# A change to a kernel

A Trainium2 kernel in raw Bass. Each change is traced through the code before it is run; then its result is given, and at the end why.

## The inputs

From the reference program:

~~~python
D_MODEL = 1024
BATCH = 1
SEQ = 256
DEPTH = 1
GDN_HEADS = 4
GDN_HEAD_DIM = 128
MLSTM_HEADS = 4
MLSTM_HEAD_DIM = 128
GDN_W = GDN_HEADS * GDN_HEAD_DIM
MLSTM_W = MLSTM_HEADS * MLSTM_HEAD_DIM
CONV_WIDTH = 4
GDN_CHUNK = 64
MLSTM_CHUNK = 64
PROJ_SIZES = (3 * GDN_W, GDN_W, GDN_HEADS, GDN_HEADS,
              2 * MLSTM_W, MLSTM_W, MLSTM_W, MLSTM_HEADS, MLSTM_HEADS)
PROJ_DIM = sum(PROJ_SIZES)
MEM_TOKENS = 256
XA_HEADS = 4
XA_HEAD_DIM = D_MODEL // XA_HEADS
PEER_HEADS = 8
PEER_N_KEYS = 128
PEER_N_EXPERTS = PEER_N_KEYS * PEER_N_KEYS
PEER_TOPK = 16
PEER_HALF = 128
PEER_QUERY_DIM = 2 * PEER_HALF
PEER_BLOCK = 128
NORM_EPS = 1e-6
DEPTH_2 = 2
N_A_LAYERS = DEPTH_2 // 2
N_B_LAYERS = DEPTH_2 - N_A_LAYERS
DN_ALPHA = (2.0 * DEPTH_2) ** 0.25
DN_BETA = (8.0 * DEPTH_2) ** -0.25
LN_EPS = 1e-5
FFN_DIM = int(math.ceil(8 * D_MODEL / 3 / 256)) * 256
SGU_HIDDEN = 4 * D_MODEL
SGU_HALF = SGU_HIDDEN // 2
SGU_GROUPS = 8
SGU_GROUP_DIM = SGU_HALF // SGU_GROUPS
def setup_inputs(seed=0):
    out = dict(first_inputs(seed))
    for name, value in second_inputs(seed + 1).items():
        if name != "x":
            out[name + "_2"] = value
    return out
def setup_inputs(seed=0):
    import zlib
    import numpy as np
    out = dict(_drawn_inputs(seed))
    spreads = {}
    factors = {'norm_mix_w': 5.847,
     'gdn_norm_w': 8.0,
     'mlstm_i_bias': 23.307,
     'mlstm_norm_w': 54.413,
     'norm_xa_w': 8.0,
     'norm_mem_w': 8.0,
     'norm_ffn_w': 64.0,
     'norm_final_w': 24.575,
     'rel_table_2': 3.962,
     'sgu_ln_g_2': 8.0,
     'sgu_ln_b_2': 51.489,
     'sgu_b_s_2': 4.709,
     'cmp_b1_2': 24.497}
    for name, (base, spread) in spreads.items():
        noise = np.random.default_rng([zlib.crc32(name.encode()), seed]).standard_normal(out[name].shape)
        drawn = base * np.exp(spread * noise) if base else spread * noise
        out[name] = jnp.asarray(drawn.astype(out[name].dtype))
    for name, factor in factors.items():
        out[name] = (out[name] * factor).astype(out[name].dtype)
    return out
~~~

## The kernel

This version passes the check below. Parts that the changes do not touch are left out, as marked.

~~~python
from contextlib import ExitStack, contextmanager
import numpy as np
import concourse.bass as bass
from concourse import mybir
F32 = mybir.dt.float32
U32 = mybir.dt.uint32
F32R = mybir.dt.float32r
ALU = mybir.AluOpType
ACT = mybir.ActivationFunctionType
AX_X = mybir.AxisListType.X
P = 128
D = 1024
SEQ = 256
TILES = SEQ // P
DC = D // P
COLS = 256
SLOT = DC * COLS
RING = 3
BUFFERS = 3
# ... lines 20 to 22 left out
HEADS = 4
HD = 128
# ... lines 25 to 27 left out
PAIRS = HEADS * TILES
PEER_HEADS = 8
# ... lines 30 to 34 left out
SGU_HALF = 2048
SGU_GROUPS = 8
# ... lines 37 to 81 left out
class Signals:
    def __init__(self, nc, ctx, size):
        self.pools = [[ctx.enter_context(nc.semaphore(f"stage_{'even' if n == 0 else 'odd'}_{m}"))
                       for m in range(size)] for n in range(2)]
        self.stage = 0
        self.taken = 0
    def new(self):
        self.taken += 1
        return self.pools[self.stage % 2][self.taken - 1]
# ... lines 91 to 98 left out
    def __init__(self, ring, loaded, used):
        self.ring, self.loaded, self.used = ring, loaded, used
        self.segments = []
        self.count = 0
        self.issued = 0
        self.taken = 0
        self.hold = 1 << 30
    def take(self, n):
        self.taken += n
        return self.taken - n
# ... lines 109 to 115 left out
    def panel(self, g):
        return self.ring[:, g % RING, :].rearrange("p (c n) -> p c n", c=DC)
    def rows(self, g):
        return self.ring[:, g % RING, :].rearrange("p (r n) -> p r n", r=2)
# ... lines 120 to 124 left out
        dst = self.ring[:, r, :]
# ... lines 126 to 149 left out
    def __init__(self, k, ctx, name, shape):
        self.hi = k.sb(ctx, name + "_hi", shape, F32R)
        self.lo = k.sb(ctx, name + "_lo", shape, F32R)
    def at(self, *index):
        return self.hi[index], self.lo[index]
class Splitter:
    def __init__(self, k, ctx, g0):
        self.k, self.g0 = k, g0
        self.parts = k.split_parts
        if self.parts is None:
            self.parts = k.sb(ctx, "split_slots", [P, BUFFERS, 2, SLOT], F32R)
        self.begun = 1 if k.begun == g0 else 0
        self.high_done = k.sig.new()
        self.eaten = k.sig.new()
    def high(self, act, n, i=0, per=0):
        if n < self.begun:
            return
        g, b = self.g0 + n, n % BUFFERS
        act.wait_ge(self.k.w.loaded[g % RING], 16 * (g // RING + per // RING * i + 1))
        if n >= BUFFERS:
            act.wait_ge(self.eaten, n - BUFFERS + 1 + per * i)
        for half in range(2):
            p = slice(half * SLOT // 2, (half + 1) * SLOT // 2)
            act.activation(self.parts[:, b, 0, p], self.k.w.slot(g)[:, p], ACT.Copy).then_inc(self.high_done, 1)
    def low(self, dve, n, i=0, per=0):
# ... lines 175 to 183 left out
    def ready(self, pe, n, i=0, per=0):
        g = self.g0 + n
        pe.wait_ge(self.k.w.used[g % RING], g // RING + per // RING * i + 1)
    def panel(self, n):
        return [self.parts[:, n % BUFFERS, q, :].rearrange("p (c n) -> p c n", c=DC) for q in range(2)]
    def rows(self, n):
        return [self.parts[:, n % BUFFERS, q, :].rearrange("p (r n) -> p r n", r=2) for q in range(2)]
    def finished(self, engine, n, i=0, per=0):
        engine.wait_ge(self.eaten, n + 1 + per * i)
class Beginning:
    def __init__(self, k):
        self.k, self.g = k, k.w.taken
        k.begun = self.g
        self.high_done = k.sig.new()
    def highs(self, act):
        for half in range(2):
            self.high(act, half)
    def lows(self, dve):
        for half in range(2):
            self.low(dve, half)
    def high(self, act, half):
        k, p = self.k, slice(half * SLOT // 2, (half + 1) * SLOT // 2)
        act.wait_ge(k.w.loaded[self.g % RING], 16 * (self.g // RING + 1))
        act.activation(k.split_parts[:, 0, 0, p], k.w.slot(self.g)[:, p], ACT.Copy).then_inc(self.high_done, 1)
    def low(self, dve, half):
        k, p = self.k, slice(half * SLOT // 2, (half + 1) * SLOT // 2)
        dve.wait_ge(self.high_done, half + 1)
        ins = dve.tensor_tensor(k.split_parts[:, 0, 1, p], k.w.slot(self.g)[:, p], k.split_parts[:, 0, 0, p].bitcast(F32),
                                ALU.subtract)
        if half == 1:
            ins.then_inc(k.w.used[self.g % RING], 1)
def passes(pe, out, left, right, start, stop):
    (lh, ll), (rh, rl) = left, right
    pe.matmul(out, lh, rh, start=start, stop=False)
    pe.matmul(out, lh, rl, start=False, stop=False)
    return pe.matmul(out, ll, rh, start=False, stop=stop)
def split_high(act, dst, src, scale=1.0):
    return act.activation(dst, src, ACT.Copy, scale=scale)
def split_low(dve, dst, src, hi, scale=1.0):
    return dve.scalar_tensor_tensor(dst, src, scale, hi.bitcast(F32), ALU.mult, ALU.subtract)
class Program:
    def __init__(self, nc, ctx, a):
        self.nc, self.ctx, self.a = nc, ctx, a
# ... lines 227 to 229 left out
        self.sig = Signals(nc, ctx, 36)
        ring = self.sb(ctx, "ring", [P, RING, SLOT])
        loaded = [ctx.enter_context(nc.semaphore(f"slot_loaded_{r}")) for r in range(RING)]
        used = [ctx.enter_context(nc.semaphore(f"slot_used_{r}")) for r in range(RING)]
        self.w = Weights(ring, loaded, used)
        self.x = self.sb(ctx, "x_natural", [P, TILES, D])
        self.xT = Split(self, ctx, "x_transposed", [P, DC, SEQ])
# ... lines 237 to 239 left out
        self.eps = self.sb(ctx, "epsilons", [P, 2])
# ... lines 241 to 247 left out
        self.psum = ctx.enter_context(nc.psum_tensor("banks", [P, 8, 512], F32))
    def sb(self, ctx, name, shape, dt=F32):
        self.names[name] = self.names.get(name, 0) + 1
        if self.names[name] > 1:
            name = f"{name}_{self.names[name]}"
        return ctx.enter_context(self.nc.sbuf_tensor(name, shape, dt))
# ... lines 254 to 260 left out
    def stage(self):
        self.sig.next_stage()
        with self.nc.Block() as block:
            yield block
# ... lines 265 to 283 left out
def over_middle(ap, n):
    return ap.unsqueeze(1).broadcast_to([ap.shape[0], n, ap.shape[1]])
# ... lines 286 to 288 left out
        landed, zeroed = k.sig.new(), k.sig.new()
# ... lines 290 to 309 left out
def turn_chunks(pe, k, src, tile, ready, first=0, normed=None):
# ... lines 311 to 313 left out
        ins = pe.transpose(k.psum[:, first + 2 * tile + c // 4, c % 4 * P:(c % 4 + 1) * P], src[:, c * P:(c + 1) * P],
                           k.ident[:, :])
# ... lines 316 to 319 left out
        N = len(jobs)
        xn = [k.sb(ctx, f"normed_{n}", [P, TILES, D]) for n in range(N)]
        stat = k.sb(ctx, "row_stats", [P, 3, TILES * N])
        warm = k.sb(ctx, "unused_root", [P, 1])
        turned = [k.sb(ctx, f"normed_T_{n}", [P, 4, 4, P]) for n in range(N)]
        landed, squares, rooted, recip, normed, banks, weighted, high, written = (k.sig.new() for _ in range(9))
        begin = Beginning(k)
# ... lines 327 to 348 left out
            def low(b):
                dst = jobs[b // 4][1]
                dve.wait_ge(high, b + 1)
                split_low(dve, dst.lo[bank_part(b % 4)], turned[b // 4][:, b % 4, :, :], dst.hi[bank_part(b % 4)]
                          ).then_inc(written, 1)
# ... lines 354 to 380 left out
    def highs(act):
        for b in range(4):
            act.wait_ge(banks, b + 1)
            split_high(act, dst.hi[bank_part(b)], bank4(k, first + b)).then_inc(high, 1)
    def lows(dve):
        for b in range(4):
            dve.wait_ge(high, b + 1)
            split_low(dve, dst.lo[bank_part(b)], bank4(k, first + b), dst.hi[bank_part(b)]).then_inc(written, 1)
    return highs, lows
def split_banks(k, first, dst, banks, high, written):
    def highs(act):
        for b in range(4):
            act.wait_ge(banks, b + 1)
            split_high(act, dst.hi[:, 2 * b:2 * b + 2, :], bank2(k, first + b)).then_inc(high, 1)
    def lows(dve):
        for b in range(4):
            dve.wait_ge(high, b + 1)
            split_low(dve, dst.lo[:, 2 * b:2 * b + 2, :], bank2(k, first + b), dst.hi[:, 2 * b:2 * b + 2, :]
                      ).then_inc(written, 1)
    return highs, lows
def bank2(k, b):
    return k.psum[:, b, :].rearrange("p (a n) -> p a n", a=2)
def panels(k, items, small=None, along=None):
    g0 = k.w.take(len(items))
# ... lines 405 to 407 left out
        split = Splitter(k, ctx, g0)
# ... lines 409 to 478 left out
            def result(m):
                if m in by_act:
                    dve.wait_ge(act_read, by_act.index(m) + 1)
                else:
                    dve.wait_ge(dve_read, by_dve.index(m) + 1)
# ... lines 484 to 500 left out
def rows_product(k, aT, slots, finish, load=None):
    g0 = k.w.take(slots)
    with ExitStack() as ctx, k.stage() as block:
        split = Splitter(k, ctx, g0)
# ... lines 505 to 533 left out
def down(pe, k, aT, w, start, stop):
    for i in range(TILES):
        own = slice(i * P, (i + 1) * P)
        for half in range(2):
            cols = slice(half * 512, (half + 1) * 512)
            ins = passes(pe, k.psum[:, 2 * i + half, :], (aT[0][:, own], aT[1][:, own]), (w[0][:, cols], w[1][:, cols]),
                         start, stop)
    return ins
# ... lines 542 to 546 left out
        def take(dve):
            done(dve)
            for i in range(TILES):
                dve.tensor_tensor(dst[:, i, :], accumulated(k, i), dst[:, i, :], ALU.add).then_inc(added, 1)
# ... lines 551 to 566 left out
    def __init__(self, k, padded, out, items):
        self.k, self.padded, self.out, self.items = k, padded, out, items
    def begin(self):
        self.step, self.shaped = self.k.sig.new(), self.k.sig.new()
    def load(self, sp):
        pass
# ... lines 573 to 589 left out
    def act(self, act, m):
        item = m - 4
        if item not in self.items:
            return
        pair = self.items.index(item)
        part = self.out[:, 2 * pair:2 * pair + 2, :]
        act.wait_ge(self.step, 8 * (pair + 1))
        act.activation(part, part, ACT.Silu).then_inc(self.shaped, 1)
def normalise_and_gate(k, s):
    with ExitStack() as ctx, k.stage() as block:
        sq = k.sb(ctx, "qk_squares", [P, 8, SEQ])
# ... lines 601 to 604 left out
        squared, sums, rooted, vstep, scaled, gates_landed, expd, logs, cums, turned, copied, gstep = \
# ... lines 606 to 703 left out
        diag, low, up, rowexp, A, Y, W, X = (mats(n) for n in
            ("gc_diagonal", "decay_low", "decay_up", "row_exp", "A", "AtW", "inv_T", "inv"))
# ... lines 706 to 708 left out
        vs, ps, acts, pools, picked, multiplied, squared, Ys, updated = (k.sig.new() for _ in range(9))
# ... lines 710 to 869 left out
        diag, work = mats("row_diagonal"), mats("row_work")
# ... lines 871 to 954 left out
        landed, gated, gained = (k.sig.new() for _ in range(3))
# ... lines 956 to 1054 left out
        sq = k.sb(ctx, "output_squares", [P, 2 * PAIRS, HD])
        c = k.sb(ctx, "output_columns", [P, 4, 2 * PAIRS])
        vs, acts, normed, banks, high, written = (k.sig.new() for _ in range(6))
        highs, lows = split_turned(k, 0, dst, banks, high, written)
        begin = Beginning(k)
# ... lines 1060 to 1108 left out
    def __init__(self, k, ctx):
        self.table = k.sb(ctx, "relative_table", [33, NH])
        self.onehot = k.sb(ctx, "bucket_onehot", [33, DISTS])
        self.rows = k.sb(ctx, "bias_by_distance", [NH, DISTS])
class MixerState:
    def __init__(self, k, ctx):
        def sb(name, shape):
            return k.sb(ctx, name, shape)
# ... lines 1117 to 1161 left out
def attend_memory(k, qT, kT, v):
    DH = D // HEADS
    scale = DH ** -0.5
# ... lines 1165 to 1168 left out
        scored, maxed, negated, expd, recip, scaled, turned, copied, mixed, high, written = (k.sig.new() for _ in range(11))
        highs, lows = split_banks(k, 0, k.xT, mixed, high, written)
        begin = Beginning(k)
# ... lines 1172 to 1239 left out
    def __init__(self, k, ctx):
        with ExitStack() as early:
            self.splits = k.sb(early, "split_slots", [P, BUFFERS, 2, SLOT], F32R)
            k.sb(early, "first_blocks", [P, PICKS_AT * SEQ - 2 * BUFFERS * SLOT])
            self.picks = PickRoom(k, early)
        self.acts = k.sb(ctx, "expert_weights", [P, KEYS, SEQ])
# ... lines 1246 to 1248 left out
        def sb(name, *shape, dt=F32):
            return k.sb(ctx, name, [P, *shape], dt)
# ... lines 1251 to 1265 left out
        self.gate = sb("picked_gates", TILES, PICKS)
        self.col = sb("gate_sums", 2, TILES * PEER_HEADS)
class ExpertTiles:
    def __init__(self, k, ctx, g0):
        self.k, self.g0 = k, g0
        self.tables = [k.a["peer_u"], k.a["peer_v"][0].rearrange("(i j) d -> j i d", j=KEYS)]
        self.sixths = k.w.ring[:, :, :].rearrange("p r (f n) -> p (r f) n", f=2)
        self.hi = k.sb(ctx, "expert_hi", [P, 2, D], F32R)
        self.lo = k.sb(ctx, "expert_lo", [P, 2, D], F32R)
        self.high_done, self.low_done, self.eaten = (k.sig.new() for _ in range(3))
        self.first = 2 * ((g0 + PEER_HEADS) % RING)
# ... lines 1277 to 1281 left out
        own = slice(half * D // 2, (half + 1) * D // 2)
        return self.hi[:, n % 2, own], self.lo[:, n % 2, own]
    def load(self, sp, n):
        if n < 6:
            last = self.g0 + PEER_HEADS - RING + n // 2
            sp.wait_ge(self.k.w.used[last % RING], last // RING + 1)
        else:
            sp.wait_ge(self.low_done, 2 * (n - 6) + 2)
        src = self.tables[n // KEYS][n % KEYS, :, :]
        sp.dma_start(self.sixths[:, self.place(n), :], src).then_inc(self.k.expert_landed[n % 6], 16)
    def high(self, act, n, half):
        if half == 0:
            act.wait_ge(self.k.expert_landed[n % 6], 16 * (n // 6 + 1))
        if n >= 2:
            act.wait_ge(self.eaten, 2 * (n - 2) + half + 1)
        split_high(act, self.halves(n, half)[0], self.landing(n, half)).then_inc(self.high_done, 1)
    def low(self, dve, n, half):
        dve.wait_ge(self.high_done, 2 * n + half + 1)
        hi, lo = self.halves(n, half)
        split_low(dve, lo, self.landing(n, half), hi).then_inc(self.low_done, 1)
DEPTH = 42
FILL_FROM = 2
GROUP = 4
# ... lines 1305 to 1312 left out
def pick_and_run_experts(k, room):
    g0 = k.w.take(PEER_HEADS)
    with ExitStack() as ctx, k.stage() as block:
        split = Splitter(k, ctx, g0)
# ... lines 1317 to 1339 left out
        def _(pe):
# ... lines 1341 to 1361 left out
            def u_products(m):
                if m >= 2:
                    pe.wait_ge(gelus, m - 1)
                for half in range(2):
                    pe.wait_ge(tiles.low_done, 2 * m + half + 1)
                    hi, lo = (part.rearrange("p (c n) -> p c n", c=DC // 2) for part in tiles.halves(m, half))
                    for c in range(DC // 2):
                        at = half * DC // 2 + c
# ... lines 1370 to 1372 left out
            def turn_picks():
                pe.wait_ge(reduced, PEER_HEADS)
                for i in range(TILES):
                    for s in range(2):
                        at = (2 * s + i) * P
# ... lines 1378 to 1391 left out
            def v_products(m):
# ... lines 1393 to 1396 left out
                for half in range(2):
                    pe.wait_ge(tiles.low_done, 2 * n + half + 1)
                    hi, lo = tiles.halves(n, half)
                    for i in range(TILES):
                        own = slice(i * P, (i + 1) * P)
# ... lines 1402 to 1481 left out
        def _(pool):
# ... lines 1483 to 1485 left out
            for h in range(PEER_HEADS):
                pool.wait_ge(hits, h + 1)
                part = r.hit[h % 2][:, :, :, :]
# ... lines 1489 to 1494 left out
        def _(dve):
            done = [0]
            lows = [0]
# ... lines 1498 to 1501 left out
            def step(ins):
# ... lines 1503 to 1558 left out
            def gate_block(m):
                seen = GROUP * scattered_before(m)
                dve.wait_ge(gelus, m + 1)
                own = acts[:, m, 0:seen]
                dve.tensor_tensor(own, gelu[:, m % 2, 0:seen], own, ALU.mult).then_inc(gated, 1)
            def multiply(g, done_blocks):
# ... lines 1565 to 1567 left out
                own = acts[:, 0:done_blocks, GROUP * g:GROUP * (g + 1)]
# ... lines 1569 to 1621 left out
def final_norm(k):
    with ExitStack() as ctx, k.stage() as block:
        gain = k.sb(ctx, "final_gain", [P, D])
        sq = k.sb(ctx, "final_squares", [P, TILES, D])
        stat = k.sb(ctx, "final_stats", [P, 3, TILES])
        banks, high, written, normed = (k.sig.new() for _ in range(4))
        highs, lows = split_turned(k, 4, k.xT, banks, high, written)
        begin = Beginning(k)
        landed, squares, rooted, vs = (k.sig.new() for _ in range(4))
        @block.sync
        def _(sp):
            sp.dma_start(gain[:, :], k.a["norm_final_w"].partition_broadcast(P)).then_inc(landed, 16)
# ... lines 1634 to 1639 left out
        def _(act):
            for i in range(TILES):
                act.activation(sq[:, i, :], k.x[:, i, :], ACT.Square, accum_out=stat[:, 0, i:i + 1]).then_inc(squares, 1)
            act.wait_ge(squares, TILES)
            act.activation(stat[:, 1, :], stat[:, 0, :], ACT.Sqrt, bias=k.eps[:, 0:1], scale=1.0 / D).then_inc(rooted, 1)
# ... lines 1645 to 1647 left out
        def _(dve):
            link = linker(dve, vs)
            dve.wait_ge(rooted, 1)
            link(dve.reciprocal(stat[:, 2, :], stat[:, 1, :]))
            dve.wait_ge(landed, 16)
            for i in range(TILES):
                for n in range(2):
                    part = k.x[:, i, n * D // 2:(n + 1) * D // 2]
                    dve.scalar_tensor_tensor(part, part, stat[:, 2, i:i + 1], gain[:, n * D // 2:(n + 1) * D // 2],
                                             ALU.mult, ALU.mult).then_inc(normed, 1)
# ... lines 1658 to 1660 left out
def load_gains(k, sp, gains, landed, which):
    layer, n = divmod(which, 3)
    sp.dma_start(gains[:, 0, :], k.a["ln_g_2"][layer, n].partition_broadcast(P)).then_inc(landed, 16)
    sp.dma_start(gains[:, 1, :], k.a["ln_b_2"][layer, n].partition_broadcast(P)).then_inc(landed, 16)
def post_norm(k, gains, last=False):
    with ExitStack() as ctx, k.stage() as block:
        sq = k.sb(ctx, "centred_squares", [P, TILES, D])
        stat = k.sb(ctx, "norm_stats", [P, 7, TILES])
        summed, negated, squared, rooted, recip, shift, scaled, gained, normed, banks, high, written = \
            (k.sig.new() for _ in range(12))
        highs, lows = split_turned(k, 4, k.xT, banks, high, written)
        begin = None if last else Beginning(k)
        halves = [slice(n * D // 2, (n + 1) * D // 2) for n in range(2)]
        @block.sync
        def _(sp):
            k.stream(sp)
            if last:
                for i in range(TILES):
                    sp.wait_ge(normed, 2 * i + 2)
# ... lines 1680 to 1682 left out
        def _(dve):
            def mean(i):
                dve.scalar_tensor_tensor(k.x[:, i, :], k.x[:, i, :], DN_ALPHA, accumulated(k, i), ALU.mult, ALU.add,
                                         accum_out=stat[:, 0, i:i + 1]).then_inc(summed, 1)
                dve.wait_ge(summed, i + 1)
                dve.tensor_scalar(stat[:, 1, i:i + 1], stat[:, 0, i:i + 1], -1.0 / D, None, ALU.mult).then_inc(negated, 1)
            def scale(i):
                dve.wait_ge(rooted, i + 1)
                dve.reciprocal(stat[:, 4, i:i + 1], stat[:, 3, i:i + 1]).then_inc(recip, 1)
                dve.wait_ge(recip, i + 1)
                dve.tensor_tensor(stat[:, 5, i:i + 1], stat[:, 1, i:i + 1], stat[:, 4, i:i + 1], ALU.mult).then_inc(shift, 1)
            def gain(i):
                dve.wait_ge(scaled, i + 1)
                dve.tensor_tensor(k.x[:, i, :], sq[:, i, :], gains[:, 0, :], ALU.mult).then_inc(gained, 1)
            def bias(i):
                dve.wait_ge(gained, i + 1)
                for cols in halves:
                    dve.tensor_tensor(k.x[:, i, cols], k.x[:, i, cols], gains[:, 1, cols], ALU.add).then_inc(normed, 1)
# ... lines 1701 to 1714 left out
        def _(act):
            def squares(i):
                act.wait_ge(negated, i + 1)
                act.activation(sq[:, i, :], k.x[:, i, :], ACT.Square, bias=stat[:, 1, i:i + 1],
                               accum_out=stat[:, 2, i:i + 1]).then_inc(squared, 1)
                act.wait_ge(squared, i + 1)
                act.activation(stat[:, 3, i:i + 1], stat[:, 2, i:i + 1], ACT.Sqrt, bias=k.eps[:, 1:2],
                               scale=1.0 / D).then_inc(rooted, 1)
            def scaling(i):
                act.wait_ge(shift, i + 1)
                act.activation(sq[:, i, :], k.x[:, i, :], ACT.Identity, bias=stat[:, 5, i:i + 1],
                               scale=stat[:, 4, i:i + 1]).then_inc(scaled, 1)
# ... lines 1727 to 1737 left out
        def _(pe):
            if not last:
                for i in range(TILES):
                    turn_chunks(pe, k, k.x[:, i, :], i, banks, 4, normed)
        k.idle_pool(block)
def swiglu(k, gains, which, final=False):
    UNITS = FFN_DIM // COLS
# ... lines 1745 to 1747 left out
    assert UNITS == 1 + TURN * turns and PER % RING == 0 and PER % BUFFERS == 0
    g0 = k.w.take(3 * UNITS)
    with ExitStack() as ctx, k.stage() as block:
        split = Splitter(k, ctx, g0)
        act_out = k.sb(ctx, "silu", [P, 2, 2, SEQ])
        hidden = Split(k, ctx, "hidden", [P, 2, 2, SEQ])
        gains_landed, silus, gated, highs, lows = (k.sig.new() for _ in range(5))
        def first(u, n):
# ... lines 1756 to 1759 left out
        def _(sp):
            load_gains(k, sp, gains, gains_landed, which)
            k.stream(sp)
            sp.wait_ge(gains_landed, 32)
        def up(pe, u, i):
            for n in range(2):
                if u >= 2:
                    pe.wait_ge((silus, gated)[n], u - 1 + TURN * i)
                split.ready(pe, first(u, n), i, PER)
                wh, wl = split.panel(first(u, n))
                for j in range(2):
                    own = slice(j * P, (j + 1) * P)
                    for c in range(DC):
                        ins = passes(pe, k.psum[:, 4 + 2 * (u % 2) + n, j * SEQ:(j + 1) * SEQ],
                                     (wh[:, c, own], wl[:, c, own]), k.xT.at(slice(0, P), c), c == 0, c == DC - 1)
                ins.then_inc(split.eaten, 1)
        def down_unit(pe, u, i):
            split.ready(pe, last(u), i, PER)
            wh, wl = split.rows(last(u))
            pe.wait_ge(lows, u + 1 + TURN * i)
            for r in range(2):
                ins = down(pe, k, hidden.at(slice(0, P), u % 2, r), (wh[:, r, :], wl[:, r, :]), u == 0 and r == 0,
                           u == UNITS - 1 and r == 1)
            ins.then_inc(split.eaten, 1)
# ... lines 1784 to 1798 left out
        def _(act):
            def silu(u, i):
                split.finished(act, first(u, 0), i, PER)
                if u >= 2:
                    act.wait_ge(gated, u - 1 + TURN * i)
                act.activation(act_out[:, u % 2, :, :], bank2(k, 4 + 2 * (u % 2)), ACT.Silu).then_inc(silus, 1)
            def high(u, i):
                act.wait_ge(gated, u + 1 + TURN * i)
                if u >= 2:
                    split.finished(act, last(u - 2), i, PER)
                split_high(act, hidden.hi[:, u % 2, :, :], act_out[:, u % 2, :, :]).then_inc(highs, 1)
            def unit(u, i):
                split.high(act, first(u, 0) + 1, i, PER)
                split.high(act, first(u, 0) + 2, i, PER)
                silu(u, i)
                split.high(act, first(u, 0) + 3, i, PER)
                high(u, i)
            split.high(act, 0)
            split.high(act, 1)
            split.high(act, 2)
            silu(0, 0)
            high(0, 0)
            run(act, unit)
        @block.vector
        def _(dve):
            def gate(u, i):
                split.finished(dve, first(u, 1), i, PER)
                dve.wait_ge(silus, u + 1 + TURN * i)
                if u >= 2:
                    dve.wait_ge(lows, u - 1 + TURN * i)
                out = act_out[:, u % 2, :, :]
                dve.scalar_tensor_tensor(out, out, 0.5, bank2(k, 5 + 2 * (u % 2)), ALU.mult, ALU.mult).then_inc(gated, 1)
            def low(u, i):
                dve.wait_ge(highs, u + 1 + TURN * i)
                split_low(dve, hidden.lo[:, u % 2, :, :], act_out[:, u % 2, :, :], hidden.hi[:, u % 2, :, :]).then_inc(lows, 1)
            def unit(u, i):
                split.low(dve, first(u, 0) + 1, i, PER)
                split.low(dve, first(u, 0) + 2, i, PER)
                split.low(dve, first(u, 0) + 3, i, PER)
                gate(u, i)
                low(u, i)
            split.low(dve, 0)
            split.low(dve, 1)
            split.low(dve, 2)
            gate(0, 0)
            low(0, 0)
# ... lines 1845 to 1970 stand in the diff
        self.k_win = k.sb(ctx, "k_win_T", [P, KVG, SEQ])
        self.v_sel = k.sb(ctx, "v_sel", [P, TILES, KVG * HDIM])
        self.v_win = k.sb(ctx, "v_win", [P, TILES, KVG * HDIM])
        self.k_cmp = k.sb(ctx, "k_cmp_T", [P, KVG, 16])
        self.v_cmp = k.sb(ctx, "v_cmp", [16, KVG, HDIM])
        self.bias = k.sb(ctx, "position_bias", [P, NH, BIAS_W])
def shared_kv(k, s):
    with ExitStack() as ctx:
        raw = [k.sb(ctx, f"kv_T_{n}", [P, 2, SEQ]) for n in range(4)]
        panels(k, [("T", k.xT, raw[0][:, :, :], None, 1.0), ("T", k.xT, raw[1][:, :, :], None, 1.0),
                   ("T", k.xT, raw[2][:, :, :], None, 1.0), ("N", k.xT, s.v_sel[:, :, :], None, 1.0),
                   ("T", k.xT, raw[3][:, :, :], None, 1.0), ("N", k.xT, s.v_win[:, :, :], None, 1.0)])
        compress(k, s, raw)
def compress(k, s, raw):
    J = CMP_LEN // 2
    g0 = k.w.take(4)
    GN = KVG * NCMP
    with ExitStack() as ctx, k.stage() as block:
        two = [k.sb(ctx, f"token_pairs_{n}", [P, KVG, SEQ]) for n in range(2)]
        blocks = [k.sb(ctx, f"cmp_blocks_{n}", [P, J, KVG, NCMP]) for n in range(2)]
        sums = k.sb(ctx, "cmp_hidden_sums", [GN, 2, COLS])
        hid = k.sb(ctx, "cmp_hidden", [P, 2, 2, GN])
        pe_cols = k.sb(ctx, "cmp_pe_columns", [P, 2 * J])
        w2 = k.sb(ctx, "cmp_w2", [P, 2, 2, HDIM])
        landed, paired, blocked, summed, turned, gelud, outs, copied = (k.sig.new() for _ in range(8))
        half = [slice(0, HDIM), slice(HDIM, P)]
        @block.sync
        def _(sp):
            sp.dma_start(pe_cols[:, :], k.a["cmp_pe_2"]).then_inc(landed, 16)
            sp.dma_start(w2[:, :, :, :], k.a["cmp_w2_2"].rearrange("s (c p) d -> p s c d", p=P)).then_inc(landed, 16)
            k.stream(sp)
            sp.wait_ge(k.bias_stored, 16)
            view = bass.AP(k.a["bias_rows"].tensor, SEQ // 2 - 1, [[NH * DISTS - 1, P], [DISTS, NH], [1, BIAS_W]])
            sp.dma_start(s.bias[:, :, :], view).then_inc(k.bias_spread, 16)
        @block.vector
        def _(dve):
            for n in range(2):
                for g in range(KVG):
                    src = raw[n][half[g % 2], g // 2, :]
                    dve.tensor_copy(two[n][half[0], g, :], src).then_inc(paired, 1)
                    dve.tensor_copy(two[n][half[1], g, 0:SEQ - 1], src[:, 1:SEQ]).then_inc(paired, 1)
            dve.wait_ge(paired, 4 * KVG)
            dve.wait_ge(landed, 32)
            for n in range(2):
# ... lines 2015 to 2018 left out
            for which, dst in ((2, s.k_sel), (3, s.k_win)):
                for g in range(KVG):
                    for h in range(2):
                        dve.tensor_copy(dst[half[h], g, :], raw[which][half[g % 2], g // 2, :]).then_inc(copied, 1)
# ... lines 2023 to 2030 left out
        def _(pe):
            pe.wait_ge(landed, 32)
            for n in range(2):
                pe.wait_ge(blocked, n + 1)
                for q in range(2):
                    use_slot(pe, k, g0 + 2 * n + q)
                for j in range(J):
                    w = k.w.panel(g0 + 2 * n + j // DC)
                    ins = pe.matmul(k.psum[0:GN, n, 0:COLS], blocks[n][:, j, :, :].rearrange("p g n -> p (g n)"),
                                    w[:, j % DC, :], start=(j == 0), stop=(j == J - 1))
                    if j % DC == DC - 1:
                        ins.then_inc(k.w.used[(g0 + 2 * n + j // DC) % RING], 1)
            for n in range(2):
                pe.wait_ge(summed, n + 1)
# ... lines 2045 to 2060 left out
        def _(act):
            for n in range(2):
                used_slot(act, k, g0 + 2 * n + 1)
                act.activation(sums[:, n, :], k.psum[0:GN, n, 0:COLS], ACT.Copy).then_inc(summed, 1)
            for n in range(2):
                act.wait_ge(turned, n + 1)
                for c in range(2):
                    act.activation(hid[:, n, c, :], k.psum[:, 2 + n, c * GN:(c + 1) * GN], ACT.Gelu,
                                   bias=k.cols[:, COL_B1 + 2 * n + c:COL_B1 + 2 * n + c + 1]).then_inc(gelud, 1)
        k.idle_pool(block)
def sparse_attention(k, s, gains):
    with ExitStack() as ctx:
        qT = k.sb(ctx, "nsa_q_T", [P, DC, SEQ])
        gates = k.sb(ctx, "nsa_gates", [P, TILES, 3 * NH])
        view = k.a["nsa_gates_w"]
        panels(k, [("T", k.xT, qT[:, 2 * n:2 * n + 2, :], None, HDIM ** -0.5) for n in range(4)],
# ... lines 2077 to 2080 left out
def attend(k, s, qT, gates):
    A, B = SEQ // 2, SEQ
    with ExitStack() as ctx, k.stage() as block:
        masks = k.sb(ctx, "cmp_masks", [P, 2, 16])
        first = [k.sb(ctx, f"scores_first_{b}", [P, 2, A]) for b in range(3)]
# ... lines 2086 to 2091 left out
        landed, scored, biased, negmax, expd, vs, weighed, turned, copied, outs, high, written = \
            (k.sig.new() for _ in range(12))
        begin = Beginning(k)
        def parts(h):
            return h // 4, slice((h % 2) * HDIM, (h % 2 + 1) * HDIM)
        @block.sync
        def _(sp):
            lo = C_MISC * P + 16
            sp.dma_start(masks[:, :, :], k.a["constants"][:, lo:lo + 32].rearrange("p (i n) -> p i n", i=2)).then_inc(landed, 16)
            k.stream(sp)
        def scores(pe, h):
            g, p = parts(h)
            bank = 2 * (h % 2)
            if h >= 2:
                pe.wait_ge(biased, 3 * (h - 1))
# ... lines 2107 to 2125 left out
        def mix(pe, h):
# ... lines 2127 to 2151 left out
        def total(dve, h):
            b = h % 3
            dve.wait_ge(vs, 5 * h + 1)
            dve.tensor_reduce(c[b][:, 1, :, 0], cs[b][:, :, 0:NCMP], AX_X, ALU.add).then_inc(vs, 1)
# ... lines 2156 to 2158 left out
        def inverse(dve, h):
            dve.wait_ge(vs, 5 * h + 3)
            dve.reciprocal(flat(h, 2), flat(h, 1)).then_inc(vs, 1)
        def gate(dve, h):
            dve.wait_ge(vs, 5 * h + 4)
            weight = c[h % 3][:, 2, :, :]
            dve.tensor_tensor(weight, weight, gates[:, :, 3 * h:3 * h + 3], ALU.mult).then_inc(vs, 1)
# ... lines 2166 to 2222 left out
        def _(act):
            def exps(h):
                b = h % 3
                for i, scored_of, done in ((1, second, 1), (0, first, 2)):
                    act.wait_ge(negmax, 3 * h + done)
                    for branch in range(2):
                        act.activation(scored_of[b][:, branch, :], scored_of[b][:, branch, :], ACT.Exp,
                                       bias=c[b][:, 0, i, branch + 1:branch + 2], accum_out=c[b][:, 1, i, branch + 1:branch + 2])
# ... lines 2231 to 2255 left out
def second_block(k):
    with ExitStack() as ctx:
        gains = k.sb(ctx, "norm_gain_bias", [P, 2, D])
# ... lines 2259 to 2267 left out
        swiglu(k, gains, 5, final=True)
def slots_of(packed, first=0):
# ... lines 2270 to 2314 left out
def mixer(k):
    a = k.a
    with ExitStack() as ctx:
        s = MixerState(k, ctx)
        bias = PositionBias(k, ctx)
# ... lines 2320 to 2343 left out
        with ExitStack() as inner:
            inner.enter_context(k.lasting_splits())
            mixed = k.sb(inner, "mixed", [P, TILES, D])
# ... lines 2347 to 2359 left out
def parameter_columns(inputs):
    rows = [inputs[n][0].reshape(-1, P) for n in ("norm_mix_w", "norm_xa_w", "norm_mem_w", "norm_ffn_w")]
# ... lines 2362 to 2365 left out
    return np.concatenate(rows, axis=0).T
# ... lines 2367 to 2387 left out
~~~

## The check

Each version is built for the chip and then run in the instruction-level simulator with its race detector on. The run must end, and the outputs must be finite and agree with the reference within bounds. A version can fail by a data race, a semaphore race, a deadlock, NaN or inf, wrong values, a read of memory that it has not written, or a refusal by the build. The simulator fills memory that was never written with NaN and refuses most reads of bytes that still belong to an earlier tile.

## Change 1, to the kernel above

~~~diff
--- before.py
+++ after.py
@@ -1845,126 +1845,179 @@
             run(dve, unit)
         k.idle_pool(block)
     post_norm(k, gains, final)
+GATED = SGU_HALF // COLS
+FIRST_MIX = GATED + 4
 def spatial_gating(k, gains):
-    with ExitStack() as ctx:
+    a = k.a
+    slots = 2 * GATED + SGU_GROUPS
+    g0 = k.w.take(slots)
+    with ExitStack() as ctx, k.stage() as block:
+        split = Splitter(k, ctx, g0)
         mixedT = Split(k, ctx, "sgu_mixed_T", [P, 16, SEQ])
-        with ExitStack() as inner:
-            gatedT = k.sb(inner, "sgu_u_T", [P, 16, SEQ])
-            v = k.sb(inner, "sgu_v", [P, TILES, SGU_HALF])
-            gb = k.sb(inner, "sgu_gain_bias", [P, 2, SGU_HALF])
-            panels(k, [("N", k.xT, v[:, :, n * COLS:(n + 1) * COLS], ACT.Gelu, 1.0) for n in range(8)]
-                   + [("T", k.xT, gatedT[:, 2 * n:2 * n + 2, :], ACT.Gelu, 1.0) for n in range(8)],
-                   along=GateNorm(k, inner, v, gb, mixedT))
-            mix_tokens(k, v, gatedT, mixedT, gb)
-        rows_product(k, mixedT, 8, left_in_banks, (gains, 1))
-    post_norm(k, gains)
-class GateNorm:
-    def __init__(self, k, ctx, v, gb, unused):
-        self.k, self.v, self.gb = k, v, gb
-        self.sq = unused.hi[:, 0:SGU_HALF // SEQ, :].rearrange("p c t -> p (c t)")
-        self.stat = k.sb(ctx, "sgu_stats", [P, 6, TILES])
-        self.first = SGU_HALF // COLS + 1
-    def begin(self):
-        (self.landed, self.summed, self.negated, self.squared, self.rooted, self.recip, self.shift, self.scaled,
-         self.gained, self.normed) = (self.k.sig.new() for _ in range(10))
-    def load(self, sp):
-        for n, name in enumerate(("sgu_ln_g_2", "sgu_ln_b_2")):
-            sp.dma_start(self.gb[:, n, :], self.k.a[name][0].partition_broadcast(P)).then_inc(self.landed, 16)
-    def dve(self, dve, m, result):
-        v, stat, gb, step = self.v, self.stat, self.gb, m - self.first
-        if step in (0, 1):
-            i = step
-            if i == 0:
-                result(SGU_HALF // COLS - 1)
-            dve.tensor_reduce(stat[:, 0, i:i + 1], v[:, i, :], AX_X, ALU.add).then_inc(self.summed, 1)
-            dve.wait_ge(self.summed, i + 1)
-            dve.tensor_scalar(stat[:, 1, i:i + 1], stat[:, 0, i:i + 1], -1.0 / SGU_HALF, None, ALU.mult
-                              ).then_inc(self.negated, 1)
-        if step == 3:
-            dve.wait_ge(self.rooted, 1)
-            dve.reciprocal(stat[:, 4, :], stat[:, 3, :]).then_inc(self.recip, 1)
-            dve.wait_ge(self.recip, 1)
-            dve.tensor_tensor(stat[:, 5, :], stat[:, 1, :], stat[:, 4, :], ALU.mult).then_inc(self.shift, 1)
-        if step in (5, 6):
-            i = step - 5
-            dve.wait_ge(self.landed, 32)
-            dve.wait_ge(self.scaled, i + 1)
-            dve.tensor_tensor(v[:, i, :], v[:, i, :], gb[:, 0, :], ALU.mult).then_inc(self.gained, 1)
-            dve.wait_ge(self.gained, i + 1)
-            dve.tensor_tensor(v[:, i, :], v[:, i, :], gb[:, 1, :], ALU.add).then_inc(self.normed, 1)
-    def act(self, act, m):
-        v, stat, step = self.v, self.stat, m - self.first
-        if step in (0, 1):
-            i = step
-            act.wait_ge(self.negated, i + 1)
-            if i == 1:
-                act.wait_ge(self.squared, 1)
-            act.activation(self.sq[:, :], v[:, i, :], ACT.Square, bias=stat[:, 1, i:i + 1],
-                           accum_out=stat[:, 2, i:i + 1]).then_inc(self.squared, 1)
-        if step == 2:
-            act.wait_ge(self.squared, 2)
-            act.activation(stat[:, 3, :], stat[:, 2, :], ACT.Sqrt, bias=self.k.eps[:, 1:2],
-                           scale=1.0 / SGU_HALF).then_inc(self.rooted, 1)
-        if step in (4, 5):
-            i = step - 4
-            act.wait_ge(self.shift, 1)
-            act.activation(v[:, i, :], v[:, i, :], ACT.Identity, bias=stat[:, 5, i:i + 1],
-                           scale=stat[:, 4, i:i + 1]).then_inc(self.scaled, 1)
-def mix_tokens(k, v, gatedT, mixedT, scratch):
-    with ExitStack() as ctx, k.stage() as block:
+        gatedT = k.sb(ctx, "sgu_u_T", [P, 16, SEQ])
+        v = k.sb(ctx, "sgu_v", [P, TILES, SGU_HALF])
+        gb = k.sb(ctx, "sgu_gain_bias", [P, 2, SGU_HALF])
         wsT = k.sb(ctx, "sgu_ws_T", [P, SGU_GROUPS, P])
         bs = k.sb(ctx, "sgu_bias", [P, SGU_GROUPS, P])
         causal = k.sb(ctx, "sgu_causal", [P, P])
-        ws_landed, masked, mixed, biased, gated, high, low = (k.sig.new() for _ in range(7))
-        begin = Beginning(k)
-        a = k.a
+        work = k.sb(ctx, "sgu_mixed_and_bias", [P, 2, 4, P])
+        parts = k.sb(ctx, "sgu_part_stats", [P, TILES, GATED, 6])
+        stat = k.sb(ctx, "sgu_stats", [P, TILES, 4])
+        (panel_read, gb_landed, ws_landed, gains_landed, counted, joined, negated, rooted, recip, centred, normed, masked,
+         mixed, biased, gated, high, low) = (k.sig.new() for _ in range(17))
+        def mixed_by(m):
+            if m < FIRST_MIX:
+                return 0
+            return min(SGU_GROUPS, m - FIRST_MIX + 2)
         @block.sync
         def _(sp):
+            for n, name in enumerate(("sgu_ln_g_2", "sgu_ln_b_2")):
+                sp.dma_start(gb[:, n, :], a[name][0].partition_broadcast(P)).then_inc(gb_landed, 16)
             sp.dma_start(wsT[:, :, :], a["sgu_w_s_2"].rearrange("s (g t) -> s g t", g=SGU_GROUPS)).then_inc(ws_landed, 16)
             sp.dma_start(causal[:, :], a["constants"][:, C_CAUSAL_T * P:(C_CAUSAL_T + 1) * P]).then_inc(ws_landed, 16)
             sp.dma_start(bs[:, :, :].rearrange("p g t -> p (g t)"),
                          a["sgu_b_s_2"][0].rearrange("g t -> (g t)").partition_broadcast(P)).then_inc(ws_landed, 16)
+            load_gains(k, sp, gains, gains_landed, 1)
             k.stream(sp)
+            sp.wait_ge(gains_landed, 32)
         @block.tensor
         def _(pe):
-            pe.wait_ge(masked, 2)
-            for g in range(SGU_GROUPS):
+            def panel(m):
+                if m >= 2:
+                    pe.wait_ge(panel_read, m - 1)
+                split.ready(pe, m)
+                wh, wl = split.panel(m)
+                for j in range(2):
+                    own = slice(j * P, (j + 1) * P)
+                    for c in range(DC):
+                        if m < GATED:
+                            left, right = k.xT.at(slice(0, P), c, own), (wh[:, c, :], wl[:, c, :])
+                        else:
+                            left, right = (wh[:, c, own], wl[:, c, own]), k.xT.at(slice(0, P), c)
+                        ins = passes(pe, k.psum[:, 4 + m % 2, j * SEQ:(j + 1) * SEQ], left, right, c == 0, c == DC - 1)
+                ins.then_inc(split.eaten, 1)
+            def mix(g):
+                if g == 0:
+                    pe.wait_ge(normed, TILES)
+                    pe.wait_ge(masked, 2)
+                if g >= 2:
+                    pe.wait_ge(biased, g - 1)
                 for half in range(2):
                     for i in range(TILES):
                         lo = g * COLS + half * P
                         at = half * SEQ + i * P
-                        ins = pe.matmul(k.psum[:, g, at:at + P], v[:, i, lo:lo + P], wsT[:, g, :], start=True, stop=True)
+                        ins = pe.matmul(k.psum[:, 6 + g % 2, at:at + P], v[:, i, lo:lo + P], wsT[:, g, :], start=True, stop=True)
                 ins.then_inc(mixed, 1)
+            def out(g):
+                pe.wait_ge(low, g + 1)
+                split.ready(pe, 2 * GATED + g)
+                wh, wl = split.rows(2 * GATED + g)
+                for r in range(2):
+                    ins = down(pe, k, mixedT.at(slice(0, P), 2 * g + r), (wh[:, r, :], wl[:, r, :]), g == 0 and r == 0,
+                               g == SGU_GROUPS - 1 and r == 1)
+                ins.then_inc(split.eaten, 1)
+            for m in range(2 * GATED):
+                panel(m)
+                for g in range(mixed_by(m - 1), mixed_by(m)):
+                    mix(g)
+            ahead = mixed_by(2 * GATED - 1)
+            for g in range(SGU_GROUPS):
+                out(g)
+                if ahead + g < SGU_GROUPS:
+                    mix(ahead + g)
         @block.scalar
         def _(act):
-            begin.highs(act)
-            for g in range(SGU_GROUPS):
+            for m in range(BUFFERS):
+                split.high(act, m)
+            def split_group(g):
                 act.wait_ge(gated, g + 1)
                 split_high(act, mixedT.hi[:, 2 * g:2 * g + 2, :], gatedT[:, 2 * g:2 * g + 2, :]).then_inc(high, 1)
+            for m in range(2 * GATED):
+                if m + BUFFERS < slots:
+                    split.high(act, m + BUFFERS)
+                split.finished(act, m)
+                dst = v[:, :, m * COLS:(m + 1) * COLS] if m < GATED else gatedT[:, 2 * (m - GATED):2 * (m - GATED) + 2, :]
+                act.activation(dst, bank2(k, 4 + m % 2), ACT.Gelu).then_inc(panel_read, 1)
+                if m == GATED:
+                    act.wait_ge(joined, TILES)
+                    act.activation(stat[:, :, 2], stat[:, :, 1], ACT.Sqrt, bias=k.eps[:, 1:2]).then_inc(rooted, 1)
+                for g in range(mixed_by(m - 2), mixed_by(m - 1)):
+                    split_group(g)
+            for g in range(mixed_by(2 * GATED - 2), SGU_GROUPS):
+                split_group(g)
+                n = 2 * GATED + BUFFERS + g - mixed_by(2 * GATED - 2)
+                if n < slots:
+                    split.high(act, n)
         @block.vector
         def _(dve):
-            begin.lows(dve)
+            def statistics(m):
+                dve.wait_ge(panel_read, m + 1)
+                for i in range(TILES):
+                    dve.bn_stats(parts[:, i, m, :], v[:, i, m * COLS:(m + 1) * COLS]).then_inc(counted, 1)
+            def join():
+                dve.wait_ge(counted, TILES * GATED)
+                for i in range(TILES):
+                    dve.bn_aggr(stat[:, i, 0:2], parts[:, i, :, :]).then_inc(joined, 1)
+                dve.wait_ge(joined, TILES)
+                dve.tensor_scalar(stat[:, :, 0], stat[:, :, 0], -1.0, None, ALU.mult).then_inc(negated, 1)
+                dve.wait_ge(negated, 1)
+            def centre(i):
+                dve.scalar_tensor_tensor(v[:, i, :], v[:, i, :], stat[:, i, 0:1], gb[:, 0, :], ALU.add, ALU.mult
+                                         ).then_inc(centred, 1)
+            def normalise(i):
+                dve.wait_ge(centred, i + 1)
+                dve.scalar_tensor_tensor(v[:, i, :], v[:, i, :], stat[:, i, 3:4], gb[:, 1, :], ALU.mult, ALU.add
+                                         ).then_inc(normed, 1)
+            def gate(g):
+                dve.wait_ge(mixed, g + 1)
+                part = work[:, g % 2, :, :]
+                dve.tensor_tensor(part, k.psum[:, 6 + g % 2, :].rearrange("p (a n) -> p a n", a=4), over_middle(bs[:, g, :], 4),
+                                  ALU.add).then_inc(biased, 1)
+                dve.wait_ge(biased, g + 1)
+                dve.wait_ge(panel_read, GATED + g + 1)
+                dst = gatedT[:, 2 * g:2 * g + 2, :]
+                dve.tensor_tensor(dst, dst, part.rearrange("p (a b) n -> p a (b n)", a=2), ALU.mult).then_inc(gated, 1)
+            def low_of(g):
+                dve.wait_ge(high, g + 1)
+                own = slice(2 * g, 2 * g + 2)
+                split_low(dve, mixedT.lo[:, own, :], gatedT[:, own, :], mixedT.hi[:, own, :]).then_inc(low, 1)
+            for m in range(BUFFERS):
+                split.low(dve, m)
             dve.wait_ge(ws_landed, 48)
             for b in range(2):
                 part = wsT[:, 4 * b:4 * b + 4, :]
                 dve.tensor_tensor(part, part, over_middle(causal[:, :], 4), ALU.mult).then_inc(masked, 1)
-            def low_of(g):
-                dve.wait_ge(high, g + 1)
-                own = slice(2 * g, 2 * g + 2)
-                split_low(dve, mixedT.lo[:, own, :], gatedT[:, own, :], mixedT.hi[:, own, :]).then_inc(low, 1)
-            work = scratch[:, :, :].rearrange("p i (c n) -> p (i c) n", n=P)
-            for g in range(SGU_GROUPS):
-                dve.wait_ge(mixed, g + 1)
-                part = work[:, 4 * g:4 * g + 4, :]
-                dve.tensor_tensor(part, k.psum[:, g, :].rearrange("p (a n) -> p a n", a=4), over_middle(bs[:, g, :], 4),
-                                  ALU.add).then_inc(biased, 1)
-                dve.wait_ge(biased, g + 1)
-                dst = gatedT[:, 2 * g:2 * g + 2, :]
-                dve.tensor_tensor(dst, dst, part.rearrange("p (a b) n -> p a (b n)", a=2), ALU.mult).then_inc(gated, 1)
-                if g >= 1:
-                    low_of(g - 1)
+            for m in range(2 * GATED):
+                if m + BUFFERS < slots:
+                    split.low(dve, m + BUFFERS)
+                if m < GATED:
+                    statistics(m)
+                if m == GATED - 1:
+                    join()
+                    dve.wait_ge(gb_landed, 32)
+                    centre(0)
+                if m == GATED:
+                    centre(1)
+                if m == GATED + 1:
+                    dve.wait_ge(rooted, 1)
+                    dve.reciprocal(stat[:, :, 3], stat[:, :, 2]).then_inc(recip, 1)
+                    dve.wait_ge(recip, 1)
+                    normalise(0)
+                if m == GATED + 2:
+                    normalise(1)
+                for g in range(mixed_by(m - 2), mixed_by(m - 1)):
+                    gate(g)
+                    if g >= 1:
+                        low_of(g - 1)
+            for g in range(mixed_by(2 * GATED - 2), SGU_GROUPS):
+                gate(g)
+                low_of(g - 1)
+                n = 2 * GATED + BUFFERS + g - mixed_by(2 * GATED - 2)
+                if n < slots:
+                    split.low(dve, n)
             low_of(SGU_GROUPS - 1)
         k.idle_pool(block)
+    post_norm(k, gains)
 class SharedKV:
     def __init__(self, k, ctx):
         self.k_sel = k.sb(ctx, "k_sel_T", [P, KVG, SEQ])
~~~

### Trace

1. Hunks in order.
   - `GATED`, `FIRST_MIX` are new. `spatial_gating` becomes one stage: `g0 = k.w.take(slots)` with `slots = 2 * GATED + SGU_GROUPS`, one `Splitter`.
   - Removed: the `panels` and `rows_product` calls, class `GateNorm`, `mix_tokens` with its `Beginning`.
   - New tiles `work`, `parts`, `stat`; `wsT`, `bs`, `causal` now live beside `v`, `gb`, `gatedT`, `mixedT`. 17 new signals.
   - Sync: loads of `gb`, `wsT`, `causal`, `bs` and the gains, then the stream.
   - PE: `panel` in banks 4 and 5, `mix` in banks 6 and 7, `out` through `down` in banks 0 to 3.
   - ACT: high splits, Gelu, one Sqrt, `split_group`. DVE: low splits, masking, `bn_stats`/`bn_aggr`, centring, gating, `low_of`.
   - `post_norm(k, gains)` follows the stage.

2. Constants. `SGU_HALF` = 2048 and `COLS` = 256, so `GATED` = 8, `FIRST_MIX` = 12, `slots` = 24. `mixed_by` gives 0 below 12, then 2, 3, 4, 5 for m = 12, 13, 14, 15. On PE, m = 12 runs mix 0 and 1, m = 13 runs 2, m = 14 runs 3, m = 15 runs 4; `ahead` = 5, so mix 5, 6, 7 follow out 0, 1, 2. All eight groups are mixed.

3. Is there room? The tiles printed as live: ring 24576, x 8192, xT 16384, gains 8192, split slots 49152, mixedT 32768, gatedT, v and gb 49152, wsT and bs 8192, causal 512, work 4096, parts 384, stat 32, eps 8. The sum is 201640 bytes. The Trainium skill's SBUF page gives about 208 KiB usable. The rest of the persistent tiles are in omitted lines, so about 11,200 bytes of room cannot be confirmed or denied; nothing printed shows a refusal. Signals: 17 plus two in the Splitter, 19 of 36.

4. Statistics. `dve.wait_ge(panel_read, m + 1)` precedes `bn_stats` on v, so Gelu output is written first. Sixteen `counted` increments are awaited before `bn_aggr`, and `joined` 2 before the negation of column 0. ACT waits `joined` 2 and reads column 1 while DVE rewrites column 0: different bytes. `centre` reads column 0 after `negated`; `normalise(i)` waits `centred` i+1, and column 3 follows `rooted` and `recip`. Could ACT still be writing v? Gelu for m = 8 and up writes `gatedT`, and panel 7 was awaited through `panel_read` 8. Closed.

5. PSUM. Panel m reuses bank 4 + m%2 after `panel_read` m-1, which is the reading of panel m-2. Mix g reuses bank 6 + g%2 after `biased` g-1, the reading of mix g-2. ACT reads bank 4 + m%2 after `split.finished(act, m)`; DVE reads bank 6 + g%2 after `mixed` g+1. The Trainium skill's PSUM page makes a bank and quadrant the unit of collision; each of these pairs is ordered by its wait.

6. `work[:, g % 2]`. Gate 2 overwrites what gate 0's multiply read. Is that read finished? Between them `low_of(0)` waits `high` 1, and ACT made that after `gated` 1. The general case is the same, as `low_of(g - 1)` stands before gate g+1. The multiply's read of `gatedT` waits for `panel_read` GATED+g+1 and its read of `part` for `biased`. That one holds.

7. Is there a cycle where the engines interleave? At DVE m = 13, `split.low(16)` needs ACT's high 16, which waits `eaten` 14, panel 13's increment. Panel 13 needs `panel_read` 12 and mix 0 and 1, whose `normed` and `masked` come from m = 10 and earlier. DVE then runs gates 0 and 1, which lets ACT's groups 0 and 1 proceed. At m = 15, high 18 waits `eaten` 16, from panel 15, which PE issues before mix 4. Mix 4 waits `biased` 3, from gate 2 at DVE m = 14. No cycle up to here.

8. Which splits are issued? ACT: `for m in range(BUFFERS): split.high(act, m)` gives 0, 1, 2 (0 possibly already begun). In the loop, `m + BUFFERS` runs from 3 to 18 for m = 0 to 15. In the tail, `mixed_by(2 * GATED - 2)` = `mixed_by(14)` = 4, so g runs 4, 5, 6, 7. There `n = 2 * GATED + BUFFERS + g - mixed_by(2 * GATED - 2)` = 16 + 3 + g - 4 gives 19, 20, 21, 22. The DVE has the same expression and the same four trips, hence lows 19 to 22.

9. Which splits are consumed? `out(g)` calls `split.ready(pe, 2 * GATED + g)`, indices 16 to 23 for g = 0 to 7. Issued are 0 to 22, that is 3 + 16 + 4 = 23 entries against `slots` = 24. Is index 23 covered anywhere? `low_of(SGU_GROUPS - 1)` after the tail works on `mixedT`, not on the weight slots. No line of the diff calls `split.high` or `split.low` with 23, and the `n < slots` guard only drops entries. Index 23 is not covered.

10. What does `ready` wait for? `pe.wait_ge(self.k.w.used[g % RING], g // RING + per // RING * i + 1)` with i = 0: the ring slot's `used` must reach the count of its fill number g0+23. The body of `Splitter.low` is omitted, but `Beginning.low` shows its kind of increment, `ins.then_inc(k.w.used[self.g % RING], 1)`, one per slot use. Fills g0+20, g0+17 and earlier of the same ring slot supply only g // RING. Could another party supply the last? PE in this stage increments only `split.eaten`, `mixed`; the next `Beginning` is in `post_norm`, a later stage, and takes g0+24, another ring slot. Nothing does.

11. Do the earlier outs get through to that wait? Out 0 to 2 need `low` 1 to 3, made at gates 1 to 3, and splits 16 to 18. High 19 waits `eaten` 17, which out 0 gives; high 20, 21, 22 wait 18, 19, 20 from out 1, 2, 3. Gates 5, 6, 7 get their mixes after out 0, 1, 2. Out 3 to 6 use splits 19 to 22. So PE reaches `out(7)`, where `low` 8 does arrive from the last `low_of`, and stops at `split.ready(pe, 23)`. ACT and DVE finish their streams; PE never does.

12. Weighing. The accesses traced in steps 4 to 6 are ordered, and the space sum shows no printed overrun. The missing split of the 24th weight slot is met on every schedule: PE's wait for `used` cannot be satisfied, so the stage never ends. The forecast is a hang at the last `out`.

Verdict before the run: it deadlocks (chance of passing: 3 in 100).

### Result

The version deadlocked.

~~~text
DeadlockException: Deadlock detected!
simulate(): machine quiescent with 40 timeline(s) still parked — deadlock:
  core 0 I-16536: parked on SemWait { wait: SyncWait { sync_type: semaphore, id: 176, ant_name: Some("slot_used_1"), wait_mode: sem_ge_imm, wait_value: Some(34), wait_reg: None }, receive_overhead_ns: 0 }
  core 0 I-17562: parked on SemWait { wait: SyncWait { sync_type: semaphore, id: 176, ant_name: Some("slot_used_1"), wait_mode: sem_ge_imm, wait_value: Some(34), wait_reg: None }, receive_overhead_ns: 29 }
~~~

## Trying a fix

Steps 8 to 10 found it. The parked wait for 34 on `slot_used_1` is `out(7)`'s for index 23, so `g0` is 77. The listing shows two of 40 timelines. A repair must supply split 23 on both ACT and DVE, after the tail loops.

~~~diff
--- before.py
+++ after.py
@@ -1949,4 +1949,5 @@
                 if n < slots:
                     split.high(act, n)
+            split.high(act, slots - 1)
         @block.vector
         def _(dve):
@@ -2017,4 +2018,5 @@
                     split.low(dve, n)
             low_of(SGU_GROUPS - 1)
+            split.low(dve, slots - 1)
         k.idle_pool(block)
     post_norm(k, gains)
~~~

High 23 waits for `eaten` 21, which `out(4)` gives, and `out(4)` needs only split 20 and `low` 5, so the added pair closes no cycle. `low` 8 is made before split 23 is awaited on DVE. No tile or signal is added. The remaining risk is a race or wrong values in the new statistics, or a fault in a later stage that the hang hid; the traced orderings make that small. Chance of passing: 88 in 100.

The patched version passed the check.

The pass confirms that the stage ends once split 23 is issued on both engines; it does not test either added line alone, and the patched version was not run on a chip. The patch cures the fault and gives up nothing of the change. The try's "must supply split 23 on both ACT and DVE, after the tail loops" is too narrow: the last trip of each tail, after split 22, would serve too.

## Why change 1 failed

The deciding rule comes from the code: a wait for a count ends only if the program makes that many increments, so each slot that PE waits for through `split.ready` needs its own split. Before the change, `panels` and `rows_product` took and split their slots in separate stages, likely all of them, as those loops are left out. A chip would hang as well (not run); the Trainium skill's hang page lists unsatisfiable semaphore waits as a cause.

The trace in hindsight. Steps 8, 9 and 10 decided it and hold. Step 10 rested on the left-out body of `Splitter.low`, inferred from `Beginning.low`; the park on `slot_used_1` supports that inference. Step 3 left space open because persistent tiles are unprinted; the build went through and the patched version passed, so the space suffices. That pass also bears out, in the simulator, the orderings of steps 4 to 7 and 11. Step 11 left the stream out; the first parked instruction is likely its refill of the same ring slot.

To carry over. When a change interleaves a producer of slots with other loops by computed offsets, list every index each loop issues, from its first to its last trip, and compare the list with the indices the consumer waits for, especially the last one.
